# A change to a kernel

A Trainium2 kernel in raw Bass. Each change is traced through the code before it is run; then its result is given, and at the end why.

## The inputs

From the reference program:

~~~python
D_MODEL = 1024
BATCH = 1
SEQ = 512
DEPTH = 2
GRID_W = 64
CTX_LEN = 256
EPS = 1e-6
NEG_INF = -1e30
NA_HEADS = 8
NA_HEAD_DIM = 64
NA_WIDTH = NA_HEADS * NA_HEAD_DIM
NA_WIN_ROWS = 8
NA_WIN_COLS = 16
NA_COL_BLOCK = 16
NA_KEY_COLS = 32
SG_GROUPS = 4
SG_GROUP_DIM = 128
SG_WIDTH = SG_GROUPS * SG_GROUP_DIM
SG_CHUNK = 128
MLA_HEADS = 8
MLA_Q_RANK = 256
MLA_KV_RANK = 128
MLA_NOPE_DIM = 64
MLA_ROPE_DIM = 32
MLA_V_DIM = 64
MLA_QK_DIM = MLA_NOPE_DIM + MLA_ROPE_DIM
MLA_BLOCK = 128
ROPE_BASE = 10000.0
N_BRANCHES = 3
BRANCH_WIDTH = 512
PEER_HEADS = 8
PEER_KEYS = 128
PEER_EXPERTS = PEER_KEYS * PEER_KEYS
PEER_QUERY_DIM = 256
PEER_HALF = PEER_QUERY_DIM // 2
PEER_TOPK = 16
PEER_TOKEN_BLOCK = 128
IN_COLS = 3 * NA_WIDTH + MLA_Q_RANK + MLA_KV_RANK + MLA_ROPE_DIM + 2 * SG_WIDTH + N_BRANCHES * D_MODEL
kernel_name = "hybrid_na_sgmlp_mla_peer_diffusion_block"
~~~

The reference program's inputs, by name, type and shape:

~~~text
x: float32 [1, 512, 1024]
c: float32 [1, 1024]
ctx: float32 [1, 256, 1024]
c_ctx: float32 [1024]
w_mod: float32 [2, 1024, 6144]
b_mod: float32 [2, 6144]
g_norm1: float32 [2, 1024]
w_in: float32 [2, 1024, 6048]
na_g_q: float32 [2, 64]
na_g_k: float32 [2, 64]
na_rpb: float32 [2, 8, 15, 31]
sg_g: float32 [2, 512]
sg_w: float32 [2, 4, 128, 128]
sg_b: float32 [2, 4, 128]
mla_g_cq: float32 [2, 256]
mla_w_uq: float32 [2, 256, 768]
mla_g_ckv: float32 [2, 128]
mla_w_uk: float32 [2, 128, 512]
mla_w_uv: float32 [2, 128, 512]
mla_g_qn: float32 [2, 64]
mla_g_qr: float32 [2, 32]
mla_g_kn: float32 [2, 64]
mla_g_kr: float32 [2, 32]
w_branch: float32 [2, 3, 512, 1024]
w_out: float32 [2, 1024, 1024]
g_norm2: float32 [2, 1024]
peer_w_q: float32 [2, 1024, 2048]
peer_k1: float32 [2, 128, 128]
peer_k2: float32 [2, 128, 128]
peer_u: float32 [2, 16384, 1024]
peer_v: float32 [2, 16384, 1024]
~~~

## The kernel

This version passes the check below. Parts that the changes do not touch are left out, as marked.

~~~python
import concourse.bass as bass
from concourse import mybir
from contextlib import ExitStack
import numpy as np
P = 128
D, SEQ, CTX, LAYERS = 1024, 512, 256, 2
T = CTX + SEQ
N = 256
DK = D // P
EPS = 1e-6
GRID_W, ROWS = 64, SEQ // 64
HEADS, HD = 8, 64
NA_W = HEADS * HD
WIN_R, WIN_C = 8, 16
Q_RANK, KV_RANK, ROPE, QK = 256, 128, 32, 96
SG_W, GROUPS = 512, 4
C_Q, C_K, C_V = 0, NA_W, 2 * NA_W
C_CQ = 3 * NA_W
C_CKV = C_CQ + Q_RANK
C_KR = C_CKV + KV_RANK
C_U = C_KR + ROPE
C_SV = C_U + SG_W
C_GATE = C_SV + SG_W
PH, PK, TOPK, NEXP = 8, 128, 16, 128 * 128
NEG = -3.0e38
GELU_C = 0.7978845608028654
W_SLOTS, W_LEN = 5, 1024
U_RING, V_RING, IDX_RING, DG_RING = 6, 4, 22, 8
DIAG_LEAD, SUM_LAG = 2, 11
PAIRS = 8
CTX_S, A_S, B_S = 0, 1, 2
SEL_KV, SEL_CQ, SEL_64, SEL_QK = 32, 64, 96, 128
RUN = 128
def constants():
    f = np.float32
    ident = np.eye(P, dtype=f)
    ones = np.full((P, 1), 1.0 / D, f)
    rot = np.zeros((P, ROPE), f)
    for j in range(16):
        rot[80 + j, j] = -1.0
        rot[64 + j, 16 + j] = 1.0
    t = np.arange(SEQ)
    nf = ROPE // 4
    inv = (np.float32(10000.0) ** (-np.arange(nf, dtype=f) / np.float32(nf))).astype(f)
    ang = np.concatenate([(t // GRID_W).astype(f)[:, None] * inv, (t % GRID_W).astype(f)[:, None] * inv], -1)
    cs = np.zeros((P, 2, SEQ), f)
    for a in (64, 80):
        cs[a:a + 16, 0] = np.cos(ang).T
        cs[a:a + 16, 1] = np.sin(ang).T
    iota = np.tile(np.arange(16, dtype=f)[None, :], (P, 1))
    fold = np.zeros((P, 2), f)
    for g in range(4):
        fold[32 * g, 0] = fold[32 * g + 1, 1] = 1.0
    half = np.zeros((P, 64), f)
    half[np.arange(P), np.arange(P) % 64] = 1.0
    sel = np.zeros((P, 160), f)
    sel[:, SEL_KV] = 1.0 / KV_RANK
    sel[:, SEL_CQ] = 1.0 / Q_RANK
    sel[:64, SEL_64] = sel[64:, SEL_64 + 1] = 1.0 / 64
    sel[:64, SEL_QK] = 1.0 / 64
    sel[64:96, SEL_QK + 1] = 1.0 / 32
    return np.concatenate([ident, ones, rot, cs.reshape(P, -1), iota.reshape(P, -1), fold, half,
                           sel], axis=1)
N_CONST = P + 1 + ROPE + 2 * SEQ + 16 + 2 + 64 + 160
def program(nc, x, ctx_in, na_bias, sg_w, sg_b, peer_u, peer_v, w_mod, w_q, w_k, w_v, w_cq, w_ckv, w_kr, w_uq, w_uk,
            w_u, w_sv, w_gate, w_branch, w_out, w_pq, peer_k, cond, columns, const, out):
    F, U32 = mybir.dt.float32, mybir.dt.uint32
    ALU, ACT, AX = mybir.AluOpType, mybir.ActivationFunctionType, mybir.AxisListType
    u_rows = peer_u.rearrange("l e d -> (l e) d")
    v_rows = peer_v.rearrange("l e d -> (l e) d")
    with ExitStack() as stack:
        def sb(name, shape, dt=F):
            return stack.enter_context(nc.sbuf_tensor(name, shape, dt))[tuple(slice(None) for _ in shape)]
        def sem(name):
            return stack.enter_context(nc.semaphore(name))
        X = sb("X", [P, DK, T])
        consts = sb("consts", [P, N_CONST])
        ident = consts[:, 0:P]
        ones = consts[:, P:P + 1].broadcast_to([P, P])
        rot = consts[:, P + 1:P + 1 + ROPE]
        o = P + 1 + ROPE
        cosT = consts[:, o:o + SEQ]
        sinT = consts[:, o + SEQ:o + 2 * SEQ]
        o += 2 * SEQ
        iota16 = consts[:, o:o + 16].unsqueeze(1).broadcast_to([P, 16, 16])
        fold = consts[:, o + 16:o + 18]
        half_id = consts[:, o + 18:o + 82]
        o += 82
        sel = consts[:, o:o + 160]
        smalls = sb("smalls", [P, LAYERS, 76])
        modraw = [smalls[:, l, 0:48] for l in range(LAYERS)]
        gain_of = [smalls[:, l, 48:76] for l in range(LAYERS)]
        modcs = sb("modc", [P, LAYERS, 48, 2])
        modc_of = [modcs[:, l] for l in range(LAYERS)]
# ... lines 95 to 108 left out
        kT = sb("kT", [P, 2, PK])
        scores = sb("scores", [P, 2, 16, PK])
        h2T = sb("h2T", [P, DK, N])
        h2cur = sb("h2cur", [P, 2, D])
        ub = sb("ub", [P, U_RING, D])
        vb = sb("vb", [P, V_RING, D])
        modrow = sb("modrow", [P, N])
        cS = sb("cS", [P, DK, 32])
        cT = vb[:, 0, 768:784].rearrange("p (k n) -> p k n", k=DK)
        tokout = sb("tokout", [P, DK, P])
        topv = sb("topv", [P, 2, 16])
        topi = sb("topi", [P, 2, 16], U32)
        topif = sb("topif", [P, 2, 16])
        cand = sb("cand", [P, 256])
        cwk = sb("cwk", [P, 256])
        wk, oh = cwk[:, 0:PK], cwk.rearrange("p (k j) -> p k j", k=16)
# ... lines 125 to 133 left out
        R_LEN = 16640
        region = sb("region", [P, R_LEN])
        def at(off, n):
            assert off + n <= R_LEN
            return region[:, off:off + n]
        def at3(off, a, n):
            return at(off, a * n).rearrange("p (a n) -> p a n", a=a)
# ... lines 141 to 151 left out
        E = 11776
        bias = at3(E, 2, 512)
        pr = at3(E + 1024, 3, 768)
        ptr = at3(E + 3328, 2, 768)
        sqn = at3(E, DK, N)
        rn_mg = at(E + 4352, N)
        rn_of = [rn_keep[:, 0, :], rn_keep[:, 0, :], rn_keep[:, 1, :]]
        sq = at3(E + 2304, 3, N)
        rs = at(E + 3072, N)
        rtmp = at(E + 3328, N)
        sig, prod = at3(E, 3, N), at3(E + 768, 2, N)
        vg = at3(E + 1280, 2, 512)
        sgtmp = at3(E + 2304, 2, 512)
        bsb = at3(E + 3328, 4, P)
        qr = at3(E + 3840, 2, N)
        banks = stack.enter_context(nc.psum_tensor("banks", [P, 8, 512], F))
        bank_full = [sem(f"bank_full{b}") for b in range(8)]
        bank_free = [sem(f"bank_free{b}") for b in range(8)]
        w_full = [sem(f"w_full{s}") for s in range(W_SLOTS)]
        w_done = sem("w_done")
        const_in = sem("const_in")
        x_in = sem("x_in")
        c_in = sem("c_in")
        c_done = sem("c_done")
        cs_zero = sem("cs_zero")
        eps_ready = sem("eps_ready")
        small_in = sem("small_in")
        gs_done = sem("gs_done")
        modrow_ready = sem("modrow_ready")
        nsq_ready = sem("nsq_ready")
        xn_ready = sem("xn_ready")
# ... lines 183 to 202 left out
        v_used = sem("v_used")
# ... lines 204 to 211 left out
        acc_copied = sem("acc_copied")
        misc_full = sem("misc_full")
        misc_free = sem("misc_free")
        out_in = sem("out_in")
        ACC, MISC = (0, 1), 2
        RING = (3, 4, 5, 6, 7)
        def bank(b):
            return banks[:, b, :]
        loads, load_at, released = [], {}, {}
        def add_load(name, src):
            load_at[name] = len(loads)
            loads.append((name, src))
# ... lines 224 to 226 left out
        TILES = [(0, 2), (0, 3), (0, 4), (0, 5), (0, 0), (0, 1), (1, 2), (1, 3), (1, 4), (1, 5)]
        tile_no = {lt: n for n, lt in enumerate(TILES)}
        def topk_step():
            u, part = divmod(bgs["front"], 7)
            assert part < 6 or bgs["a"] >= PAIRS * (u - IDX_RING + 1)
            bgs["front"] += 1
            plan.append(("topk", u, part) if part < 4 else ((("gnorm", u), ("relay", u), ("index", u))[part - 4]))
        def misc_clear():
            if bgs["front"] % 7 == 6:
                topk_step()
# ... lines 237 to 270 left out
        def emit(step, cost=0.0):
            plan.append(step)
            pace["cost"] += cost
            if pace["steps"] is None or not pace["marks"]:
                return
            step_cost = pace["steps"][len(pace["marks"]) - 1]
            pace["owed"] += cost
            while pace["owed"] >= step_cost:
                pace["owed"] -= step_cost
                if not bg_step():
                    pace["owed"] = 0.0
        def mark():
            pace["marks"].append(pace["cost"])
        def until_tail(tile):
            while pace["steps"] is not None and bgs["a"] < PAIRS * PH * (tile + 1):
                bg_step()
        def until_front(tile):
            while pace["steps"] is not None and bgs["d"] <= PAIRS * PH * tile:
                bg_step()
            while pace["steps"] is not None and bgs["front"] < 7 * PH * (tile + 1):
                topk_step()
        fences = [0]
        def fence():
            fences[0] += 1
            emit(("fence", fences[0]))
        mods = []
        def some_mods(n):
            for _ in range(n):
                if mods:
                    l, c = mods.pop(0)
                    for hf in range(2):
                        add_load((l, "mod", c, hf), w_mod[l, c, hf])
                    if c not in (0, 8):
                        emit(("modt", l, c - 1), 0.4)
                    emit(("modr", l, c), 1.2)
                    if c in (7, 23):
                        emit(("modt", l, c), 0.4)
                        emit(("gains", l, 0 if c == 7 else 1))
        def item(key, raws, p0, p1, picks, row, spread, gains, dest, rope=None, load=None):
            return dict(key=key, raws=raws, p0=p0, p1=p1, pick=picks, row=row, spread=spread, gain=gains, dest=dest,
                        rope=rope, load=load)
# ... lines 312 to 330 left out
        def cq_items(l, s, dst, row):
            return [item((l, s, "cq", a), [("h", DK, P)], 0, P, [(SEL_CQ, 0, P)], row, [(0, P, row)], [G_CQ + a],
                         dst[:, a, :], load=((l, s, "cq", a), w_cq[l, a])) for a in range(2)]
        def kq_stage(l, s, queries):
            t0 = N * s
            again = 1 if l == 0 and s == CTX_S and queries else 0
            emit(("norm", l, s, "kq" if s or queries else "kc"), 6.0)
            emit(("h_wait", "kq"))
            loc = t0 - CTX
            kdst = nakc if s == 0 else nakl[:, :, loc:loc + N]
            items = []
            for what, g, dst, src in ((("q", G_Q, naq[s], w_q), ("k", G_K, kdst, w_k)) if queries else (("k", G_K, kdst, w_k),)):
                for ch in range(4):
                    r = len(items) * 2
                    items.append(item((l, s, what, ch, again), [("h", DK, P)], 0, P, [(SEL_64, 0, P)], r,
                                      [(0, 64, r), (64, P, r + 1)], [g], dst[:, ch, :],
                                      load=((l, s, what, ch, again), src[l, ch])))
            r = len(items) * 2
            items.append(item((l, s, "ckv", again), [("h", DK, P)], 0, P, [(SEL_KV, 0, P)], r, [(0, P, r)], [G_CKV],
                              ckvT[:, t0:t0 + N], load=((l, s, "ckv", again), w_ckv[l, 0])))
            items.append(item((l, s, "kr", again), [("h", DK, ROPE)], 64, 96, [(SEL_QK, 64, 96)], r, [(64, 96, r + 1)], [G_KR],
                              krT[64:96, t0:t0 + N], rope=krT[64:96, t0:t0 + N] if s else None,
                              load=((l, s, "kr", again), w_kr[l, 0])))
            if queries and s != B_S:
                items.extend(cq_items(l, s, cq_keep, 20))
            name = ("kq", s, again)
            batches[(l, name)] = items
            def values():
                for c in range(4):
                    add_load((l, s, "v", c, again), w_v[l, c])
                emit(("values", l, s, again), 14.0)
                some_mods(4)
            run_batch(l, s, name, items, 3.9, values)
# ... lines 364 to 381 left out
        def na_stage(l, segments):
            units = []
            for s in segments:
                for t in (0, 1):
                    for h in range(HEADS):
                        p0, ch = 64 * (h % 2), h // 2
                        rows, cols = slice(p0, p0 + 64), slice(64 * h, 64 * h + 64)
                        un = dict(key=(l, s, "na", t, h), q=naq[s][rows, ch, t * P:(t + 1) * P], po=p0,
                                  dest=aT[s][rows, ch, t * P:(t + 1) * P], bias=None)
                        if s:
                            un["k"] = [(nakl[rows, ch, :], 512), (nakc[rows, ch, :], 256)]
                            un["v"] = [vnal[:, a, cols] for a in range(4)] + [vnac[:, a, cols] for a in range(2)]
                            un["bias"] = len(bias_order)
                            bias_order.append((fences[0], un["key"], na_bias[l, h, 2 * (s - 1) + t]))
                        else:
                            un["k"] = [(nakc[rows, ch, :], 256)]
                            un["v"] = [vnac[:, a, cols] for a in range(2)]
                        units.append(un)
            units_of[(l, segments[0], "na")] = units
            run_units(l, segments[0], "na", units, 5.4 if segments[0] else 2.6, lambda i: some_mods(1))
        def mla_stage(l, s):
            km, vm, qm = (km_l, vm_l, qm_l) if s else (km_c, vm_c, qm_c)
            t0, nk = N * s, (T if s else N)
            emit(("kr_rows", l, s))
            if s == B_S:
                emit(("renorm", l, s, "mla"), 0.5)
                emit(("h_wait", "mla"))
                name = ("cq", s)
                batches[(l, name)] = cq_items(l, s, cqT_b, 0)
                run_batch(l, s, name, batches[(l, name)], 3.9)
            for grp in range(2):
                add_load((l, s, "uq", grp), w_uq[l, grp])
                add_load((l, s, "uk", grp), w_uk[l, grp])
                items, r = [], 0
                for hh in range(4):
                    items.append(item((l, s, "mq", grp, hh), [("cq", 2, QK, hh * QK, 4 * QK)], 0, QK, [(SEL_QK, 0, QK)], r,
                                      [(0, 64, r), (64, 96, r + 1)], [G_QQ], qm[0:QK, hh, :],
                                      rope=qm[64:96, hh, :] if s else None, load=((l, s, "uq", grp), None)))
                    r += 2
                for hh in range(4):
                    for k0 in range(0, nk, N):
                        items.append(item((l, s, "mk", grp, hh, k0), [("ckv", k0, 64, hh * 64)], 0, 64, [(SEL_64, 0, 64)], r,
                                          [(0, 64, r)], [G_KN], km[0:64, hh, k0:k0 + N], load=((l, s, "uk", grp), None)))
                        r += 1
                assert r <= 32
                name = ("hd", s, grp)
                batches[(l, name)] = items
                def values(grp=grp):
                    for m in range(nk // N):
                        emit(("vm", l, s, grp, m), 1.0)
                run_batch(l, s, name, items, 1.4, values)
                units = []
                for t in (0, 1):
                    for hh in range(4):
                        h = 4 * grp + hh
                        p0 = 64 * (h % 2)
                        cols = slice(64 * hh, 64 * hh + 64)
                        ks = [(km[0:QK, hh, 0:512], 512), (km[0:QK, hh, 512:768], 256)] if s else [(km[0:QK, hh, 0:N], N)]
                        units.append(dict(key=(l, s, "mla", t, h), q=qm[0:QK, hh, t * P:(t + 1) * P], po=p0, k=ks, bias=None,
                                          v=[vm[:, a, cols] for a in range(nk // P)],
                                          dest=mT[p0:p0 + 64, h // 2, t * P:(t + 1) * P]))
                units_of[(l, s, ("mla", grp))] = units
                run_units(l, s, ("mla", grp), units, 5.4 if s else 2.6, lambda i: some_mods(1) if i % 2 else None)
# ... lines 445 to 484 left out
                    emit(("sc", l, s, cc - 1), 0.8)
                if cc == 2:
                    mark()
                if cc and cc % 2 == 0:
                    bgs["avail"] += 1
            bgs["avail"] += PH
        def layer_tail(l, s):
            mla_stage(l, s)
            fence()
            if l == 0 and s == CTX_S:
                mods.extend((1, c) for c in range(24))
            merge_stage(l, s)
            query_stage(l, s)
            fence()
        def schedule(steps):
            for a in (plan, loads, pace["marks"], bias_order, mods):
                a.clear()
            for a in (load_at, batches, units_of, bsb_no):
                a.clear()
            fences[0] = 0
            pace.update(owed=0.0, cost=0.0, steps=steps)
            bgs.update(avail=0, front=0, d=0, g=0, a=0, rate=1)
            mods.extend((0, c) for c in range(8))
            some_mods(8)
            mods.extend((0, c) for c in range(8, 24))
            kq_stage(0, CTX_S, False)
            fence()
            for l in range(LAYERS):
                for s in (A_S, B_S):
                    if l:
                        until_tail(tile_no[(0, 2 * s + 1)])
                    kq_stage(l, s, True)
                    fence()
                if l:
                    mark()
                    until_tail(tile_no[(0, 1)])
                    kq_stage(l, CTX_S, False)
                    fence()
                na_stage(l, (A_S, B_S))
                fence()
                layer_tail(l, A_S)
                layer_tail(l, B_S)
                if l == 0:
                    kq_stage(0, CTX_S, True)
                    fence()
                    na_stage(0, (CTX_S,))
                    fence()
                    layer_tail(0, CTX_S)
            while steps is not None and bg_step():
                pass
        schedule(None)
        marks = pace["marks"] + [pace["cost"]]
        schedule([(b - a) / RUN for a, b in zip(marks, marks[1:])])
        jobs = {}
        misc_no = {}
        block = stack.enter_context(nc.Block())
        def whole(eng, key):
            b, turn = jobs[key]
            eng.wait_ge(bank_full[b], turn + 1)
            return bank(b)
        def emptied(eng, key):
            b, turn = jobs[key]
            eng.wait_ge(bank_free[b], turn + 1)
        def frees(ins, key):
            ins.then_inc(bank_free[jobs[key][0]], 1)
        def w_value(name):
            n = ring_no[name]
            return n % W_SLOTS, 16 * (n // W_SLOTS + 1)
        ring_names = [name for name, _ in loads if name[0] != "bias"]
        ring_no = {name: n for n, name in enumerate(ring_names)}
        def fence_wait(eng, n):
            eng.drain().then_inc(stage_end, 1)
            eng.wait_ge(stage_end, 3 * n)
# ... lines 558 to 560 left out
        def _(pe):
# ... lines 562 to 565 left out
            def fill(key):
                b = RING[cnt["job"] % len(RING)]
                cnt["job"] += 1
                if b == cnt["held"]:
                    b = RING[cnt["job"] % len(RING)]
                    cnt["job"] += 1
                jobs[key] = (b, used[b])
                if used[b]:
                    pe.wait_ge(bank_free[b], used[b])
                used[b] += 1
                return bank(b)
            def fills(ins, key):
                ins.then_inc(bank_full[jobs[key][0]], 1)
            def weights(name):
                s, v = w_value(name)
                pe.wait_ge(w_full[s], v)
                return wring[:, s, :]
            def last_by_bank(name, key):
                released[name] = (bank_full[jobs[key][0]], jobs[key][1] + 1)
            def last_by_count(name, ins):
                cnt["wd"] += 1
                ins.then_inc(w_done, 1)
                released[name] = (w_done, cnt["wd"])
            def feature(key, load, src, terms=DK, step=P, wo=0, release=True):
                bk = fill(key)
                w = weights(load)
                for k in range(terms):
                    ins = nc.tensor.matmul(bk[:, 0:N], w[:, k * step + wo:k * step + wo + P], src[:, k, :],
                                           start=(k == 0), stop=(k == terms - 1))
                fills(ins, key)
                if release:
                    last_by_bank(load, key)
# ... lines 598 to 614 left out
            def misc_job(kind):
                m = cnt["misc"]
                cnt["misc"] += 1
                misc_no[kind] = m
                if m:
                    pe.wait_ge(misc_free, m)
                return bank(MISC)
            pe.wait_ge(const_in, 16)
            pe.wait_ge(c_done, 1)
            for step in plan:
                op = step[0]
                if op == "modr":
                    _, l, n = step
                    key = (l, "modr", n)
                    bk = fill(key)
                    for hf in range(2):
                        name = (l, "mod", n, hf)
                        w = weights(name)
                        for g in range(4):
                            k = 4 * hf + g
                            ins = nc.tensor.matmul(bk[32 * g:32 * g + 32, 0:256], cS[:, k, :], w[:, g * 256:(g + 1) * 256],
                                                   start=(hf == 0), stop=(hf == 1), tile_position=(0, 32 * g))
                        if hf == 0:
                            last_by_count(name, ins)
                    fills(ins, key)
                    last_by_bank((l, "mod", n, 1), key)
                elif op == "modt":
                    _, l, n = step
                    key = (l, "modt", n)
                    bk = fill(key)
                    cnt["mod"] += 1
                    pe.wait_ge(modrow_ready, cnt["mod"])
                    for a in range(2):
                        ins = nc.tensor.matmul(bk[:, 2 * a:2 * a + 2], modrow[:, a * P:(a + 1) * P], fold,
                                               start=True, stop=True)
                    fills(ins, key)
                elif op == "norm":
                    key = step
                    bk = fill(key)
                    cnt["nsq"] += 1
                    pe.wait_ge(nsq_ready, cnt["nsq"])
                    for k in range(DK):
                        ins = nc.tensor.matmul(bk[:, 0:N], ones, sqn[:, k, :], start=(k == 0), stop=(k == DK - 1))
                    fills(ins, key)
                elif op == "h_wait":
                    cnt["h"] += 1
                    pe.wait_ge(h_ready, cnt["h"])
                    h_src[0] = hT_of[step[1]]
                elif op == "raw":
# ... lines 664 to 691 left out
                elif op == "stat":
# ... lines 693 to 695 left out
                    cnt["sq"] += 1
                    pe.wait_ge(sq_ready, cnt["sq"])
                    which, q0, q1 = it["pick"][0]
                    off = which - it["row"]
# ... lines 700 to 826 left out
                elif op == "fence":
                    fence_wait(pe, step[1])
                elif op == "head":
                    tile = step[1]
                    tt = tile % 2
                    for g in range(2):
                        for hf in range(2):
                            bk = misc_job(("head", tile, g, hf))
                            for j in range(4):
                                tok = tt * P + 64 * g
                                for r in range(2):
                                    ins = nc.tensor.matmul(bk[64 * r:64 * r + 64, j * P:(j + 1) * P],
                                                           h2T[:, 4 * hf + j, tok:tok + 64], ident, start=True, stop=True,
                                                           tile_position=(0, 64 * r))
                            ins.then_inc(misc_full, 1)
                elif op == "relay":
                    u = step[1]
                    bk = misc_job(("relay", u))
                    pe.wait_ge(vals_ready, u + 1)
                    pairs = vals[:, u % 2, :].rearrange("p (q r) -> p q r", r=2)
                    for g in range(2):
                        for r in range(2):
                            ins = nc.tensor.matmul(bk[64 * r:64 * r + 64, 16 * g:16 * g + 16], ident[:, 64 * g:64 * g + 64],
                                                   pairs[:, :, r], start=True, stop=True, tile_position=(0, 64 * r))
                    ins.then_inc(misc_full, 1)
                elif op == "sum":
                    _, u, r = step
# ... lines 854 to 856 left out
                    if first and tile:
                        pe.wait_ge(acc_copied, 2 * tile)
                    pe.wait_ge(diag_ready, 2 * p + 2)
                    for g in range(2):
                        n = 2 * p + g
                        pe.wait_ge(v_full[n % V_RING], 16 * (n // V_RING + 1))
                    for a in range(2):
                        for g in range(2):
                            n = 2 * p + g
                            ins = nc.tensor.matmul(bank(ACC[a])[64 * g:64 * g + 64, :], dg[:, n % DG_RING, :],
                                                   vb[:, n % V_RING, a * 512:(a + 1) * 512], start=first, stop=last,
                                                   tile_position=(0, 64 * g), skip_group_check=True)
                    ins.then_inc(v_used, 1)
                elif op == "tail":
                    tile = step[1]
                    pe.wait_ge(acc_copied, 2 * tile + 2)
                    for hf in range(2):
                        bk = misc_job(("tail", tile, hf))
                        for j in range(4):
                            ins = nc.tensor.transpose(bk[:, j * P:(j + 1) * P], tokout[:, 4 * hf + j, :], ident)
                        ins.then_inc(misc_full, 1)
        @block.scalar
        def _(act):
            chain = [0]
            cnt = dict(mod=0, xn=0, neg=0, sgt=0, sgv=0, sigs=0, gs=0)
            last_spread, last_tail = [None], [None]
            t_hist, o_hist, sig_hist, mod_keys = [], [], [], []
            def link(ins):
                chain[0] += 1
                ins.then_inc(act_chain, 1)
                act.wait_ge(act_chain, chain[0])
            act.wait_ge(c_in, 16)
            act.wait_ge(cs_zero, 1)
            link(nc.scalar.activation(cS[:, :, 0:2], cT[:, :, :], ACT.Sigmoid))
            act.wait_ge(x_in, 16 * 3)
            act.wait_ge(eps_ready, 1)
            act.wait_ge(small_in, 16)
            act.wait_ge(const_in, 16)
            for step in plan:
                op = step[0]
                if op == "modr":
                    _, l, n = step
                    key = (l, "modr", n)
                    bk = whole(act, key)
                    if mod_keys:
                        whole(act, mod_keys[-1])
                    frees(nc.scalar.activation(modrow, bk[:, 0:256], ACT.Copy), key)
                    emptied(act, key)
                    act.sem_inc(modrow_ready, 1)
                    mod_keys.append((l, "modt", n))
                    cnt["mod"] += 1
                elif op in ("norm", "renorm"):
                    _, l, s, kind = step
                    t0 = N * s
                    if op == "norm":
                        if kind == "n2":
                            emptied(act, (l, s, "out", 7))
                        elif l:
                            act.wait_ge(misc_free, misc_no[("tail", tile_no[(0, 2 * s + 1)], 1)] + 1)
                        nc.scalar.activation(sqn, X[:, :, t0:t0 + N], ACT.Square).then_inc(nsq_ready, 1)
                        bk = whole(act, step)
# ... lines 918 to 1041 left out
                elif op == "topk" and step[2] == 2:
                    u = step[1]
                    act.wait_ge(best_ready, u + 1)
                    if u >= 2:
                        act.wait_ge(misc_full, misc_no[("relay", u - 2)] + 1)
                    nc.scalar.activation(vals[:, u % 2, 16:32], best, ACT.Exp, bias=nbest,
                                         accum_out=gsum[:, u % 2:u % 2 + 1]).then_inc(gate_exp, 1)
                elif op == "head":
                    tile = step[1]
                    if tile:
                        act.wait_ge(u_used, 128 * tile)
                    for g in range(2):
                        for hf in range(2):
                            act.wait_ge(misc_full, misc_no[("head", tile, g, hf)] + 1)
                            nc.scalar.activation(h2cur[:, g, 512 * hf:512 * hf + 512], bank(MISC),
                                                 ACT.Copy).then_inc(misc_free, 1)
                elif op == "gelu":
                    u = step[1]
                    act.wait_ge(z_ready, u + 1)
                    nc.scalar.activation(tanh[:, u % 2, :], zarg[:, u % 2, :], ACT.Tanh).then_inc(tanh_ready, 1)
                elif op == "diag":
# ... lines 1063 to 1066 left out
                    if p >= DG_RING // 2:
                        act.wait_ge(v_used, p - DG_RING // 2 + 1)
                    for g in range(2):
                        n = 2 * p + g
                        j = 2 * r + g
                        nc.scalar.activation(dg[:, n % DG_RING, :], half_id, ACT.Copy,
                                             scale=wgt[:, u % 2, j:j + 1]).then_inc(diag_ready, 1)
                elif op == "tail":
                    tile = step[1]
                    act.wait_ge(v_used, 64 * (tile + 1))
                    if last_tail[0] is not None:
                        act.wait_ge(misc_full, misc_no[("tail", last_tail[0], 1)] + 1)
                    last_tail[0] = tile
                    for a in range(2):
                        nc.scalar.activation(tokout[:, 4 * a:4 * a + 4, :], bank(ACC[a]).rearrange("p (k q) -> p k q", k=4),
                                             ACT.Copy).then_inc(acc_copied, 1)
        @block.vector
        def _(dve):
            chain = [0]
            cnt = dict(sc=0, bias=0, sgt=0, sigs=0, gexp=0, kt=0)
            t_hist = []
            def link(ins):
                chain[0] += 1
                ins.then_inc(dve_chain, 1)
                dve.wait_ge(dve_chain, chain[0])
            def topk_part(u, part):
# ... lines 1093 to 1102 left out
                elif part == 2:
# ... lines 1104 to 1112 left out
                    link(nc.vector.max(best[:, 8:16], cwk))
                    nc.vector.tensor_scalar(nbest, best[:, 0:1], -1.0, None, ALU.mult).then_inc(best_ready, 1)
                    link(nc.vector.max_index(pos[:, 8:16], best[:, 8:16], cwk))
                else:
# ... lines 1117 to 1122 left out
                        link(nc.vector.tensor_tensor(oh, oh, topif[:, a, :].unsqueeze(1).broadcast_to([P, 16, 16]), ALU.mult))
                        link(nc.vector.tensor_reduce(expert[:, a, :], oh, axis=AX.X, op=ALU.add))
                    link(nc.vector.scalar_tensor_tensor(out=vals[:, u % 2, 0:16], in0=expert[:, 0, :], scalar=float(PK),
                                                        in1=expert[:, 1, :], op0=ALU.mult, op1=ALU.add))
            dve.wait_ge(c_in, 16)
            dve.wait_ge(act_chain, 1)
            nc.vector.tensor_tensor(cS[:, :, 0:2], cS[:, :, 0:2], cT[:, :, :], ALU.mult).then_inc(c_done, 1)
            dve.wait_ge(small_in, 16)
            for l in range(LAYERS):
                for g, f in ((G_Q, 0.125), (G_QQ, float(QK) ** -0.5)):
                    link(nc.vector.tensor_scalar(gain_of[l][:, g:g + 1], gain_of[l][:, g:g + 1], f, None, ALU.mult))
            dve.wait_ge(const_in, 16)
            dve.wait_ge(x_in, 16 * 3)
            for step in plan:
# ... lines 1137 to 1155 left out
                elif op in ("norm", "renorm"):
# ... lines 1157 to 1162 left out
                    for k in range(DK):
                        nc.vector.tensor_tensor(hT_of[kind][:, k, :], X[:, k, t0:t0 + N], rn, ALU.mult).then_inc(xn_ready, 1)
                elif op == "root":
                    _, l, name = step
# ... lines 1167 to 1198 left out
                        link(nc.vector.tensor_reduce(st[:, 0:1], whole(dve, un["key"] + ("s", 1))[:, 0:256], axis=AX.X,
                                                     op=ALU.max, negate=True))
# ... lines 1201 to 1209 left out
                        nc.vector.tensor_reduce(st[:, 2:3], whole(dve, un["key"] + ("s", 0))[:, 0:N], axis=AX.X, op=ALU.max,
                                                negate=True).then_inc(neg_max, 1)
                    else:
                        for a, (_, w) in enumerate(un["k"]):
                            ins = nc.vector.tensor_reduce(st[:, a:a + 1], whole(dve, un["key"] + ("s", a))[:, 0:w], axis=AX.X,
                                                          op=ALU.max, negate=True)
# ... lines 1216 to 1294 left out
                elif op == "index":
# ... lines 1296 to 1299 left out
                    if u >= IDX_RING:
                        dve.wait_ge(v_used, PAIRS * (u - IDX_RING + 1))
                    src = bank(MISC)[:, 0:32].rearrange("p (g q c) -> p g q c", g=2, q=2)
                    nc.vector.tensor_scalar(idx[:, u % IDX_RING, :].rearrange("p (c g) -> p g c", g=2), src[:, :, 0, :],
# ... lines 1304 to 1306 left out
                elif op == "dots":
                    _, u, r = step
                    if r == 0 and u % PH == 0:
                        dve.wait_ge(misc_free, misc_no[("head", u // PH, 1, 1)] + 1)
                    for g in range(2):
                        j = 2 * r + g
                        n = TOPK * u + j
                        dve.wait_ge(u_full[n % U_RING], 16 * (n // U_RING + 1))
                        nc.vector.tensor_tensor_reduce(out=ub[:, n % U_RING, :], in0=ub[:, n % U_RING, :], in1=h2cur[:, g, :],
                                                       scale=1.0, scalar=0.0, op0=ALU.mult, op1=ALU.add,
                                                       accum_out=dots[:, u % 2, j:j + 1]).then_inc(u_used, 1)
                elif op == "gelu":
# ... lines 1319 to 1322 left out
                    link(nc.vector.tensor_scalar(z, z, 0.044715 * GELU_C, GELU_C, ALU.mult, ALU.add))
                    nc.vector.tensor_tensor(z, z, d, ALU.mult).then_inc(z_ready, 1)
                elif op == "wgt":
                    u = step[1]
                    d, w = dots[:, u % 2, :], wgt[:, u % 2, :]
                    dve.wait_ge(tanh_ready, u + 1)
                    if u >= 2:
                        dve.wait_ge(v_used, PAIRS * (u - 1))
                    link(nc.vector.scalar_tensor_tensor(out=w, in0=tanh[:, u % 2, :], scalar=1.0, in1=d, op0=ALU.add,
                                                        op1=ALU.mult))
                    nc.vector.scalar_tensor_tensor(out=w, in0=w, scalar=0.5, in1=gate[:, u % IDX_RING, :], op0=ALU.mult,
                                                   op1=ALU.mult).then_inc(wgt_ready, 1)
                elif op == "tail":
                    tile = step[1]
                    l, t = TILES[tile]
                    strm = 1 if t < 2 else 0
                    for hf in range(2):
                        dve.wait_ge(misc_full, misc_no[("tail", tile, hf)] + 1)
                        for j in range(4):
                            k = 4 * hf + j
                            xx = X[:, k, t * P:(t + 1) * P]
                            ins = nc.vector.scalar_tensor_tensor(out=xx, in0=bank(MISC)[:, j * P:(j + 1) * P],
                                                                 scalar=modc_of[l][:, 40 + k, strm:strm + 1], in1=xx,
                                                                 op0=ALU.mult, op1=ALU.add)
                        ins.then_inc(misc_free, 1)
        @block.gpsimd
        def _(pool):
            pool.memset(epsc[:, :], EPS).then_inc(eps_ready, 1)
            pool.memset(cS[:, :, :], 0.0).then_inc(cs_zero, 1)
            for step in plan:
                op = step[0]
                if op == "dots":
                    _, u, r = step
                    if r == 0:
                        pool.wait_ge(idx_ready, u + 1)
                    for g in range(2):
                        j = 2 * r + g
                        n = TOPK * u + j
                        if n >= U_RING:
                            pool.wait_ge(u_used, n - U_RING + 1)
                        pool.indirect_dma_start(ub[:, n % U_RING, :], None, u_rows,
                                                bass.IndirectOffsetOnAxis(ap=idx[:, u % IDX_RING, j:j + 1], axis=0)
                                                ).then_inc(u_full[n % U_RING], 16)
                elif op == "sum":
                    _, u, r = step
                    p = PAIRS * u + r
                    if p >= 2:
                        pool.wait_ge(v_used, p - 1)
                    for g in range(2):
                        j = 2 * r + g
                        n = TOPK * u + j
                        pool.indirect_dma_start(vb[:, n % V_RING, :], None, v_rows,
                                                bass.IndirectOffsetOnAxis(ap=idx[:, u % IDX_RING, j:j + 1], axis=0)
                                                ).then_inc(v_full[n % V_RING], 16)
        @block.sync
        def _(sp):
            sp.dma_start(consts[:, :], const).then_inc(const_in, 16)
            sp.dma_start(cT[:, :, :], cond).then_inc(c_in, 16)
            sp.dma_start(smalls[:, :, :], columns).then_inc(small_in, 16)
            sp.dma_start(X[:, :, 0:CTX], ctx_in).then_inc(x_in, 16)
            sp.dma_start(X[:, :, CTX:CTX + N], x[:, :, 0:N]).then_inc(x_in, 16)
            sp.dma_start(X[:, :, CTX + N:T], x[:, :, N:SEQ]).then_inc(x_in, 16)
            kt_done = 0
            for name, src in loads:
                if name[0] == "bias":
                    nb = name[1]
                    fence_no, _, rows = bias_order[nb]
                    if nb % 32 == 0:
                        sp.wait_ge(stage_end, 3 * fence_no)
                    if nb >= 2:
                        b, turn = jobs[bias_order[nb - 2][1] + ("s", 0)]
                        sp.wait_ge(bank_free[b], turn + 1)
                    sp.dma_start(bias[:, nb % 2, :], rows).then_inc(bias_in[nb % 2], 16)
                    continue
                if name[-1] == "sgw":
                    sp.wait_ge(stage_end, 3 * bsb_no[(name[0], name[1])][1])
                    sp.dma_start(bsb, sg_b[name[0]:name[0] + 1].rearrange("l g q -> l (g q)").broadcast_to([P, GROUPS * P])
                                 .rearrange("p (g q) -> p g q", g=GROUPS)).then_inc(bsb_in, 16)
                if name[2:] == ("pq", 0) and name[0] == kt_done:
                    if kt_done:
                        b, turn = jobs[(kt_done - 1, CTX_S, "sc", 15)]
                        sp.wait_ge(bank_full[b], turn + 1)
                    sp.dma_start(kT[:, :, :], peer_k[kt_done]).then_inc(kt_in, 16)
                    kt_done += 1
                n = ring_no[name]
                if n >= W_SLOTS:
                    done, value = released[ring_names[n - W_SLOTS]]
                    sp.wait_ge(done, value)
                sp.dma_start(wring[:, n % W_SLOTS, 0:src.shape[1]], src).then_inc(w_full[n % W_SLOTS], 16)
            for s in (A_S, B_S):
                sp.wait_ge(misc_free, misc_no[("tail", tile_no[(1, 2 * s + 1)], 1)] + 1)
                sp.dma_start(out[:, :, N * (s - 1):N * s], X[:, :, N * s:N * (s + 1)]).then_inc(out_in, 16)
            sp.wait_ge(out_in, 32)
_DIRECT = ['x', 'ctx', 'na_rpb', 'sg_w', 'sg_b', 'peer_u', 'peer_v']
def tiled(w, rows, cols):
    w = np.asarray(w)
    lead, (k, n) = w.shape[:-2], w.shape[-2:]
    z = len(lead)
    a = w.reshape(lead + (k // rows, rows // P, P, n // cols, cols))
    a = a.transpose(tuple(range(z)) + (z + 3, z, z + 2, z + 1, z + 4))
    return a.reshape(lead + (n // cols, k // rows, P, (rows // P) * cols))
def bias_layout(rpb):
    pad = np.pad(np.asarray(rpb), ((0, 0), (0, 0), (0, 0), (0, 1)), constant_values=-1e30)
    q, k = np.arange(SEQ), np.arange(SEQ)
    row = (k // GRID_W)[None, :] - (q // GRID_W)[:, None] + WIN_R - 1
    qc, kc = (q % GRID_W)[:, None], (k % GRID_W)[None, :]
    start = np.clip(qc - WIN_C // 2, 0, GRID_W - WIN_C)
    col = np.where((kc >= start) & (kc < start + WIN_C), kc - qc + WIN_C - 1, 2 * WIN_C - 1)
    a = pad[:, :, row, col]
    return a.reshape(a.shape[0], a.shape[1], SEQ // P, P, SEQ)
def as_columns(inputs):
    def chunks(name):
        a = np.asarray(inputs[name])
        return a.reshape(LAYERS, -1, P).transpose(0, 2, 1)
    def stacked(*names):
        rows = [np.asarray(inputs[n]) if n else np.zeros((LAYERS, 64), np.float32) for n in names]
        a = np.concatenate(rows, axis=1)
        return np.pad(a, ((0, 0), (0, P - a.shape[1])))[:, :, None]
    return np.concatenate([chunks('b_mod'), chunks('g_norm1'), chunks('g_norm2'), stacked('na_g_q', 'na_g_q'),
                           stacked('na_g_k', 'na_g_k'), chunks('sg_g'), chunks('mla_g_cq'), chunks('mla_g_ckv'),
                           stacked('mla_g_qn', 'mla_g_qr'), stacked('mla_g_kn'), stacked(None, 'mla_g_kr'),
                           ], axis=2)
def kernel(**inputs):
# ... lines 1446 to 1451 left out
    def feed(name, a):
        a = _np.ascontiguousarray(a)
        arrays[name] = a
        args.append(nc.dram_tensor(name, a.shape, _mybir.dt.from_np(a.dtype), kind="ExternalInput").ap())
# ... lines 1456 to 1465 left out
    def by_chunk(a, rows, cols):
        return tiled(a, rows, cols)
# ... lines 1468 to 1489 left out
    args.append(nc.dram_tensor("out_0_dram", (P, D // P, SEQ), _mybir.dt.float32, kind="ExternalOutput").ap())
# ... lines 1491 to 1495 left out
~~~

## The check

Each version is built for the chip and then run in the instruction-level simulator with its race detector on. The run must end, and the outputs must be finite and agree with the reference within bounds. A version can fail by a data race, a semaphore race, a deadlock, NaN or inf, wrong values, a read of memory that it has not written, or a refusal by the build. The simulator fills memory that was never written with NaN and refuses most reads of bytes that still belong to an earlier tile. The race detector takes semaphore waits and drains, with what follows from them, as order. Queue order serves between TensorE's matmuls and transposes, except in the row-tile case below; on another engine it does not order a compute instruction's write after an earlier compute instruction's read, whatever the distance. It also counts as data races, when nothing orders them, two engines on one PSUM bank and 32-partition quadrant, reads included; two matmuls from different row tiles of one tiling mode into one bank and quadrant; and two Pool instructions in which different Q7 cores both read or both write the same 16 partitions, the cores being counted from each operand's start partition. A wait on an engine's compute instruction covers its earlier compute instructions. Most reads of SBUF or PSUM bytes last written under another tensor's name are refused, padding included.

## Change 1, to the kernel above

~~~diff
--- before.py
+++ after.py
@@ -24,13 +24,13 @@
 PH, PK, TOPK, NEXP = 8, 128, 16, 128 * 128
 NEG = -3.0e38
 GELU_C = 0.7978845608028654
-W_SLOTS, W_LEN = 5, 1024
-U_RING, V_RING, IDX_RING, DG_RING = 6, 4, 22, 8
+W_SLOTS, W_LEN = 4, 1024
+U_RING, V_RING, IDX_RING, DG_RING = 6, 6, 21, 8
 DIAG_LEAD, SUM_LAG = 2, 11
 PAIRS = 8
 CTX_S, A_S, B_S = 0, 1, 2
 SEL_KV, SEL_CQ, SEL_64, SEL_QK = 32, 64, 96, 128
-RUN = 128
+RUN, QUERY_STEP = 120, 4.3
 def constants():
     f = np.float32
     ident = np.eye(P, dtype=f)
@@ -48,9 +48,6 @@
         cs[a:a + 16, 0] = np.cos(ang).T
         cs[a:a + 16, 1] = np.sin(ang).T
     iota = np.tile(np.arange(16, dtype=f)[None, :], (P, 1))
-    fold = np.zeros((P, 2), f)
-    for g in range(4):
-        fold[32 * g, 0] = fold[32 * g + 1, 1] = 1.0
     half = np.zeros((P, 64), f)
     half[np.arange(P), np.arange(P) % 64] = 1.0
     sel = np.zeros((P, 160), f)
@@ -59,9 +56,9 @@
     sel[:64, SEL_64] = sel[64:, SEL_64 + 1] = 1.0 / 64
     sel[:64, SEL_QK] = 1.0 / 64
     sel[64:96, SEL_QK + 1] = 1.0 / 32
-    return np.concatenate([ident, ones, rot, cs.reshape(P, -1), iota.reshape(P, -1), fold, half,
+    return np.concatenate([ident, ones, rot, cs.reshape(P, -1), iota.reshape(P, -1), half,
                            sel], axis=1)
-N_CONST = P + 1 + ROPE + 2 * SEQ + 16 + 2 + 64 + 160
+N_CONST = P + 1 + ROPE + 2 * SEQ + 16 + 64 + 160
 def program(nc, x, ctx_in, na_bias, sg_w, sg_b, peer_u, peer_v, w_mod, w_q, w_k, w_v, w_cq, w_ckv, w_kr, w_uq, w_uk,
             w_u, w_sv, w_gate, w_branch, w_out, w_pq, peer_k, cond, columns, const, out):
     F, U32 = mybir.dt.float32, mybir.dt.uint32
@@ -83,9 +80,8 @@
         sinT = consts[:, o + SEQ:o + 2 * SEQ]
         o += 2 * SEQ
         iota16 = consts[:, o:o + 16].unsqueeze(1).broadcast_to([P, 16, 16])
-        fold = consts[:, o + 16:o + 18]
-        half_id = consts[:, o + 18:o + 82]
-        o += 82
+        half_id = consts[:, o + 16:o + 80]
+        o += 80
         sel = consts[:, o:o + 160]
         smalls = sb("smalls", [P, LAYERS, 76])
         modraw = [smalls[:, l, 0:48] for l in range(LAYERS)]
@@ -112,10 +108,9 @@
         h2cur = sb("h2cur", [P, 2, D])
         ub = sb("ub", [P, U_RING, D])
         vb = sb("vb", [P, V_RING, D])
-        modrow = sb("modrow", [P, N])
-        cS = sb("cS", [P, DK, 32])
-        cT = vb[:, 0, 768:784].rearrange("p (k n) -> p k n", k=DK)
-        tokout = sb("tokout", [P, DK, P])
+        cT = sb("cT", [P, DK, 2])
+        cS = sb("cS", [P, DK, 2])
+        tokout = sb("tokout", [P, 4, P])
         topv = sb("topv", [P, 2, 16])
         topi = sb("topi", [P, 2, 16], U32)
         topif = sb("topif", [P, 2, 16])
@@ -155,6 +150,7 @@
         ptr = at3(E + 3328, 2, 768)
         sqn = at3(E, DK, N)
         rn_mg = at(E + 4352, N)
+        modrow_of = [vb[:, 0, 0:N], at(E + 4608, N)]
         rn_of = [rn_keep[:, 0, :], rn_keep[:, 0, :], rn_keep[:, 1, :]]
         sq = at3(E + 2304, 3, N)
         rs = at(E + 3072, N)
@@ -173,7 +169,6 @@
         x_in = sem("x_in")
         c_in = sem("c_in")
         c_done = sem("c_done")
-        cs_zero = sem("cs_zero")
         eps_ready = sem("eps_ready")
         small_in = sem("small_in")
         gs_done = sem("gs_done")
@@ -488,6 +483,7 @@
                 if cc and cc % 2 == 0:
                     bgs["avail"] += 1
             bgs["avail"] += PH
+            mark()
         def layer_tail(l, s):
             mla_stage(l, s)
             fence()
@@ -518,6 +514,7 @@
                 if l:
                     mark()
                     until_tail(tile_no[(0, 1)])
+                    mark()
                     kq_stage(l, CTX_S, False)
                     fence()
                 na_stage(l, (A_S, B_S))
@@ -534,7 +531,11 @@
                 pass
         schedule(None)
         marks = pace["marks"] + [pace["cost"]]
-        schedule([(b - a) / RUN for a, b in zip(marks, marks[1:])])
+        steps = []
+        for n in range(0, len(marks) - 1, 2):
+            here, query_end, run_end = (marks + marks[-1:])[n:n + 3]
+            steps += [QUERY_STEP, (run_end - query_end) / (RUN - (query_end - here) / QUERY_STEP) + 1e-3]
+        schedule(steps)
         jobs = {}
         misc_no = {}
         block = stack.enter_context(nc.Block())
@@ -632,7 +633,7 @@
                         w = weights(name)
                         for g in range(4):
                             k = 4 * hf + g
-                            ins = nc.tensor.matmul(bk[32 * g:32 * g + 32, 0:256], cS[:, k, :], w[:, g * 256:(g + 1) * 256],
+                            ins = nc.tensor.matmul(bk[32 * g:32 * g + 2, 0:256], cS[:, k, :], w[:, g * 256:(g + 1) * 256],
                                                    start=(hf == 0), stop=(hf == 1), tile_position=(0, 32 * g))
                         if hf == 0:
                             last_by_count(name, ins)
@@ -645,8 +646,10 @@
                     cnt["mod"] += 1
                     pe.wait_ge(modrow_ready, cnt["mod"])
                     for a in range(2):
-                        ins = nc.tensor.matmul(bk[:, 2 * a:2 * a + 2], modrow[:, a * P:(a + 1) * P], fold,
-                                               start=True, stop=True)
+                        for g in range(4):
+                            ins = nc.tensor.matmul(bk[:, 2 * a:2 * a + 2], modrow_of[l][32 * g:32 * g + 2, a * P:(a + 1) * P],
+                                                   ident[32 * g:32 * g + 2, 32 * g:32 * g + 2], start=(g == 0), stop=(g == 3),
+                                                   tile_position=(32 * g, 0))
                     fills(ins, key)
                 elif op == "norm":
                     key = step
@@ -869,11 +872,11 @@
                     ins.then_inc(v_used, 1)
                 elif op == "tail":
                     tile = step[1]
-                    pe.wait_ge(acc_copied, 2 * tile + 2)
                     for hf in range(2):
+                        pe.wait_ge(acc_copied, 2 * tile + hf + 1)
                         bk = misc_job(("tail", tile, hf))
                         for j in range(4):
-                            ins = nc.tensor.transpose(bk[:, j * P:(j + 1) * P], tokout[:, 4 * hf + j, :], ident)
+                            ins = nc.tensor.transpose(bk[:, j * P:(j + 1) * P], tokout[:, j, :], ident)
                         ins.then_inc(misc_full, 1)
         @block.scalar
         def _(act):
@@ -886,8 +889,7 @@
                 ins.then_inc(act_chain, 1)
                 act.wait_ge(act_chain, chain[0])
             act.wait_ge(c_in, 16)
-            act.wait_ge(cs_zero, 1)
-            link(nc.scalar.activation(cS[:, :, 0:2], cT[:, :, :], ACT.Sigmoid))
+            link(nc.scalar.activation(cS[:, :, :], cT[:, :, :], ACT.Sigmoid))
             act.wait_ge(x_in, 16 * 3)
             act.wait_ge(eps_ready, 1)
             act.wait_ge(small_in, 16)
@@ -900,7 +902,10 @@
                     bk = whole(act, key)
                     if mod_keys:
                         whole(act, mod_keys[-1])
-                    frees(nc.scalar.activation(modrow, bk[:, 0:256], ACT.Copy), key)
+                    for g in range(4):
+                        rows = slice(32 * g, 32 * g + 2)
+                        ins = nc.scalar.activation(modrow_of[l][rows, :], bk[rows, 0:256], ACT.Copy)
+                    frees(ins, key)
                     emptied(act, key)
                     act.sem_inc(modrow_ready, 1)
                     mod_keys.append((l, "modt", n))
@@ -1078,7 +1083,9 @@
                         act.wait_ge(misc_full, misc_no[("tail", last_tail[0], 1)] + 1)
                     last_tail[0] = tile
                     for a in range(2):
-                        nc.scalar.activation(tokout[:, 4 * a:4 * a + 4, :], bank(ACC[a]).rearrange("p (k q) -> p k q", k=4),
+                        if a:
+                            act.wait_ge(misc_full, misc_no[("tail", tile, 0)] + 1)
+                        nc.scalar.activation(tokout, bank(ACC[a]).rearrange("p (k q) -> p k q", k=4),
                                              ACT.Copy).then_inc(acc_copied, 1)
         @block.vector
         def _(dve):
@@ -1126,7 +1133,7 @@
                                                         in1=expert[:, 1, :], op0=ALU.mult, op1=ALU.add))
             dve.wait_ge(c_in, 16)
             dve.wait_ge(act_chain, 1)
-            nc.vector.tensor_tensor(cS[:, :, 0:2], cS[:, :, 0:2], cT[:, :, :], ALU.mult).then_inc(c_done, 1)
+            nc.vector.tensor_tensor(cS[:, :, :], cS[:, :, :], cT[:, :, :], ALU.mult).then_inc(c_done, 1)
             dve.wait_ge(small_in, 16)
             for l in range(LAYERS):
                 for g, f in ((G_Q, 0.125), (G_QQ, float(QK) ** -0.5)):
@@ -1348,7 +1355,6 @@
         @block.gpsimd
         def _(pool):
             pool.memset(epsc[:, :], EPS).then_inc(eps_ready, 1)
-            pool.memset(cS[:, :, :], 0.0).then_inc(cs_zero, 1)
             for step in plan:
                 op = step[0]
                 if op == "dots":
@@ -1366,8 +1372,8 @@
                 elif op == "sum":
                     _, u, r = step
                     p = PAIRS * u + r
-                    if p >= 2:
-                        pool.wait_ge(v_used, p - 1)
+                    if p >= V_RING // 2:
+                        pool.wait_ge(v_used, p - V_RING // 2 + 1)
                     for g in range(2):
                         j = 2 * r + g
                         n = TOPK * u + j
~~~

### Trace

1. The diff, hunk by hunk.
- Constants: `W_SLOTS` 5→4, `V_RING` 4→6, `IDX_RING` 22→21, `RUN` 120, new `QUERY_STEP`.
- `fold` leaves `constants()`; `N_CONST` shrinks by 2; `half_id` and `sel` offsets move by 2.
- SBUF: `modrow` goes; `cT` and `cS` become `[P, DK, 2]` tensors; `tokout` becomes `[P, 4, P]`.
- New `modrow_of = [vb[:, 0, 0:N], at(E + 4608, N)]`.
- Semaphore `cs_zero`, its memset and its wait go.
- Two more `mark()` calls, and a new computation of `steps`.
- PE `modr`: output `bk[32 * g:32 * g + 2, 0:256]`.
- PE `modt`: four matmuls per `a`, with `tile_position=(32 * g, 0)`, accumulating into one place.
- PE `tail`: the `acc_copied` wait moves into the `hf` loop; reads `tokout[:, j, :]`.
- ACT: sigmoid over all of `cS`; `modr` copies four 2-partition slices; `tail` writes all of `tokout` twice with a new `misc_full` wait.
- DVE: multiply over all of `cS`. Pool: `sum` wait written in terms of `V_RING`.

2. Constants. The concatenation has widths 128 + 1 + 32 + 1024 + 16 + 64 + 160 = 1425, equal to the new `N_CONST`. `iota16` takes `o:o + 16`, `half_id` takes `o + 16:o + 80`, and `sel` starts at `o + 80`. The offsets match the array.

3. Space, per partition. `vb` grows by 2 × 4096 = 8192 bytes. If `wring` is sized by `W_SLOTS`, it loses 4096; `tokout` loses 2048, `modrow` 1024, `cS` 960, `consts` 8; `cT` adds 64. The net is about 120 bytes, less one `idx`/`gate` slot. The allocations of `wring`, `idx` and `gate` are left out, so no total can be formed. `at(E + 4608, N)` ends at 11776 + 4608 + 256 = 16640 = `R_LEN`, so the assert holds.

4. `cS` and `cT`. SP writes `cT` and raises `c_in` by 16. ACT waits `c_in >= 16` and writes all 16 elements per partition of `cS`. DVE waits `act_chain >= 1`, multiplies, raises `c_done`; PE waits `c_done >= 1`. With no padding columns left in `cS`, the removed memset and its single wait `cs_zero` leave nothing unwritten.

5. PE `modr`. `cS[:, k, :]` is `[128, 2]`, so M = 2, and the output `bk[32 * g:32 * g + 2, 0:256]` has 2 partitions starting at 0, 32, 64, 96, matching the column tile `(0, 32 * g)`. Each `g` has its own quadrant, `start` at `hf == 0` and an accumulate at `hf == 1`. ACT then reads only `bk[rows, 0:256]` with `rows` 0:2, 32:34, 64:66, 96:98, exactly the written partitions. The `frees` increment rides on the fourth copy, and a wait on it covers the earlier three.

6. PE `modt`, shapes. For `a = 0, g = 0`: stationary `modrow_of[l][0:2, 0:128]` gives K = 2, M = 128; moving `ident[0:2, 0:2]` gives N = 2; output `bk[:, 0:2]` is 128 partitions by 2 columns. For `g = 3`: partitions 96:98 of both operands, row tile 96. The Trainium skill, "TensorE: Matmul & The Clock Gate", states that the row of the tile position must equal the operands' start partition and the column the output's start partition; `(32 * g, 0)` meets both. The sum over `g` of the transposed slices equals what `fold` produced. The second group's `start` at `a = 1` clears bits after group `a = 0` has ended, so the values would be right if the writes were ordered.

7. PE `modt`, order. Are the four matmuls of one `a` ordered?
- `g = 0`: row tile 0 into `bk[0:128, 0:2]`, `start=True`.
- `g = 1`: row tile 32 into the same bank, partitions and columns.
- `g = 2`, `g = 3`: row tiles 64 and 96, same place.
All four have K = 2 and M = 128, so they share one tiling mode. Between them stands no `wait_ge`, no `then_inc` and no drain; the only increment is `fills(ins, key)` after the eighth matmul. The Trainium skill, "PSUM — Partial Sum Buffer", states that different row tiles may not access one bank at the same time, that software has to synchronise them, and that at one or two fp32 columns the collision gives silently wrong sums. The check withdraws queue order across row tiles and counts such a pair as a data race. Nothing in the printed loop closes this.

8. When step 7 is met. `schedule` opens with `some_mods(8)`: `c = 0` emits `("modr", 0, 0)`; `c = 1` emits `("modt", 0, 0)` and then `("modr", 0, 1)`. `pace["marks"]` is empty then, so no background step comes between. The first `modt` is the second step of the plan. PE takes bank `RING[1]` = 4, waits `modrow_ready >= 1`, which ACT raises after `emptied(act, key)`, and issues `g = 0` and `g = 1` back to back. The conflict arises on every schedule.

9. `modrow_of` ownership. Layer 0 uses `vb[:, 0, 0:256]`: ACT writes 8 partitions under the name `vb`, PE reads those same 8. The next ACT write waits `whole(act, mod_keys[-1])`, the fill of the previous `modt`, which closes write after read. Pool's first gather into `vb` slot 0 waits on nothing in `sum` for `p < 3`, but follows `idx_ready` on its queue; how that chains back to the last layer-0 `modt` runs through `bg_step` and `query_stage`, which are left out. Layer 1 uses region elements 16384 to 16640; `rn_mg` ends at 16384 and `ptr` at 11776 + 3328 + 1536 = 16640, so `ptr` overlaps it. Layer-1 mods are queued only after `mla_stage(0, CTX_S)` and a fence, but `some_mods` calls in later attention stages could meet `ptr` if mods remain; `merge_stage` is left out, so this stays a possible and much later hazard.

10. `tail`. ACT, tile 0: waits `v_used >= 64`, copies `ACC[0]` to `tokout`, `acc_copied` = 1. PE `hf = 0` waits 1, transposes, raises `misc_full`. ACT `a = 1` waits `misc_no[("tail", 0, 0)] + 1`, overwrites `tokout`, `acc_copied` = 2. PE `hf = 1` waits 2, and `misc_job` waits DVE's `misc_free`. For tile 9 the values are 19 and 20. The next tile's first write waits on `("tail", last_tail[0], 1)`. No cycle forms.

11. Rings. Pool `sum`: pair `p = 3` writes slots 6 % 6 = 0 and 1, last read by pair 0, and waits `v_used >= 1`; `p = 10` writes slots 2 and 3, read by pair 7, and waits 8. PE's `v_full` wait uses `n // V_RING + 1` and scales. `W_SLOTS` and `IDX_RING` enter their waits by name; whether four weight slots suffice for `run_batch` is in lines left out.

12. Pacing. `steps` gains two entries per two marks, indexed by `len(pace["marks"]) - 1`; the padding `marks + marks[-1:]` supplies the last triple. The assert in `topk_step` depends on `bg_step`, which is left out, so a build-time failure is not shown by the printed lines.

13. Weighing. The row-tile conflict in `modt` is certain and comes at the second plan step, ahead of the possible `ptr` and `vb` overlaps. The printed operands satisfy the tile-position rule, so a build refusal ranks lower. The forecast is a data race on PSUM bank 4 between the `g = 0` and `g = 1` matmuls of `("modt", 0, 0)`.

Verdict before the run: it fails with a data race (chance of passing: 6 in 100).

### Result

The version failed with a data race.

~~~text
PsumBankConflict: PSUM bank conflict (core 0): PE WRITE(banks) and the earlier PE WRITE(banks) both use PSUM bank 4, partitions 0-31, and nothing orders them: the earlier instruction is PE instruction #9 and engine PE is only synchronized with PE instructions through #8. PSUM collision: two Tensor Engine matmuls from different row tiles (stationary operands at SBUF partitions 0 and 32, tiling mode 32x128) write the same PSUM bank quadrant (partitions 0-127 and 0-127) without ordering. The PE array runs different row tiles of one tiling mode concurrently; on trn2 this is NRT error 1004 (PSUM_COLLISION) at 4 or more fp32 columns per matmul and silently wrong sums at 1-2 columns.
Prior Instruction I-65 :  PE Matmult wait:S[modrow_ready]>=1 out=[dt.float32@banks_set+2048:[[4096, 128], [1, 2]]] in=[dt.float32@consts_set:[[1425, 2], [1, 2]], dt.float32@vb_set:[[6144, 2], [1, 128]]] start_tensor_calc=True stop_tensor_calc=False tile_size=(32, 128) tile_position=(0, 0) 
Current Instruction I-66 :  PE Matmult out=[dt.float32@banks_set+2048:[[4096, 128], [1, 2]]] in=[dt.float32@consts_set+45632:[[1425, 2], [1, 2]], dt.float32@vb_set+196608:[[6144, 2], [1, 128]]] start_tensor_calc=False stop_tensor_calc=False tile_size=(32, 128) tile_position=(32, 0) 
~~~

## Trying a fix

Step 7 found this fault. Instructions I-65 and I-66 are its `g = 0` and `g = 1` matmuls, row tiles 0 and 32, on PSUM bank 4. A repair must order all eight row-tile switches, `a = 0` to `a = 1` included; a semaphore keeps the two-column `cS` and its space.

~~~diff
--- before.py
+++ after.py
@@ -170,4 +170,5 @@
         c_in = sem("c_in")
         c_done = sem("c_done")
+        modt_turn = sem("modt_turn")
         eps_ready = sem("eps_ready")
         small_in = sem("small_in")
@@ -648,4 +649,7 @@
                     for a in range(2):
                         for g in range(4):
+                            if a or g:
+                                ins.then_inc(modt_turn, 1)
+                                pe.wait_ge(modt_turn, 7 * (cnt["mod"] - 1) + 4 * a + g)
                             ins = nc.tensor.matmul(bk[:, 2 * a:2 * a + 2], modrow_of[l][32 * g:32 * g + 2, a * P:(a + 1) * P],
                                                    ident[32 * g:32 * g + 2, 32 * g:32 * g + 2], start=(g == 0), stop=(g == 3),
~~~

Each of the first seven matmuls raises `modt_turn`, and PE waits for that count before the next; the eighth keeps `fills`. The values run 1 to 7 for the first `modt` and 8 to 14 for the second, so none is skipped. The new semaphore replaces the removed `cs_zero` in number. The main remaining risk is a hidden fault: `modrow_of[1]` overlapping `ptr`, or four weight slots being too few. The likely placement of the layer-1 mods before attention makes passing more probable. Chance of passing: 80 in 100.

The patched version passed the check.

The run confirms that ordering the `modt` matmuls ends the race and that nothing behind it fails the check; the patched version was not run on a chip. "all eight row-tile switches" is wrong: eight matmuls have seven switches, which the factor `7` in the patch counts. The patch cures the fault, with every wait needed in one bank. It gives up the overlap of row tiles and keeps the rest of the change.

## Why change 1 failed

The deciding rule is in the check and in the Trainium skill, "PSUM — Partial Sum Buffer": different row tiles may not write one bank and quadrant at once, and software must order them. By that page a chip is harmed too: with 2 fp32 columns the sums go silently wrong. Before the change, one 128-row matmul with `fold` per `a` left no second row tile, so queue order was enough.

The trace in hindsight. Step 7 decided it, and step 8 placed it exactly in the plan. One detail of step 12 does not hold on the printed lines: the printed `mark()` calls come to 12 (two in each of five `layer_tail` calls, two before layer 1's context `kq_stage`), so `marks` has 13 entries and the last triple, at `n = 10`, needs no padding. This has no bearing on the failure.

The build got through, which settles the open points in steps 3 (space, with `wring`, `idx` and `gate` unprinted) and 12 (the `topk_step` assert), and agrees with step 6 on the tile positions.

Steps 9 and 11 left points open that rested on left-out lines. The patched version keeps `modrow_of`, with its overlap of `vb` slot 0 (layer 0) and of `ptr` (layer 1, where `modrow_of[1]` and `ptr` both end at 16640), and keeps four weight slots. It passed with them, so the check found neither a race nor a deadlock there. For `ptr` this is likely because the layer-1 mods end before the next attention stage, but the lines that would show it are not printed.

To carry over. When a change splits one matmul into slices of the contraction with different row values in `tile_position`, check whether the pieces write the same PSUM bank and quadrant. If they do, put a wait or an explicit drain between them, use a single full-height matmul, or give each row tile its own bank.
